# A change to a kernel

A Trainium2 kernel in raw Bass. Each change is traced through the code before it is run; then its result is given, and at the end why.

## The inputs

From the reference program:

~~~python
D_MODEL = 1024
BATCH = 1
SEQ = 256
DEPTH = 2
PLE_DIM = 256
N_MIXERS = 2
D_FF = 2816
FFN_HALF = 0.5
MLA_HEADS = 16
MLA_Q_RANK = 512
MLA_KV_RANK = 256
MLA_NOPE = 64
MLA_ROPE = 32
MLA_V = 64
ROPE_THETA = 10000.0
FOX_HEADS = 16
FOX_HEAD_DIM = 64
Q_BLOCK = 128
EPS = 1e-6
N_MLA_LAYERS = (DEPTH + N_MIXERS - 1) // N_MIXERS
N_FOX_LAYERS = DEPTH // N_MIXERS
DEPTH_2 = 1
BRANCH_W = D_MODEL // 2
POOL_WINDOWS = (2, 4, 8, 16)
N_POOL_GROUPS = len(POOL_WINDOWS)
POOL_GROUP_W = BRANCH_W // N_POOL_GROUPS
DILATED_GROUPS = ((128, 1), (512, 4), (2048, 16))
N_ATT_GROUPS = len(DILATED_GROUPS)
HEAD_DIM = 64
HEADS_PER_GROUP = BRANCH_W // HEAD_DIM
N_ATT_HEADS = N_ATT_GROUPS * HEADS_PER_GROUP
QKV_W = N_ATT_HEADS * HEAD_DIM
NUM_BUCKETS = 32
MAX_DISTANCE = 1024
IN_W = 2 * BRANCH_W + 3 * QKV_W + BRANCH_W + 2 * D_MODEL
RMS_EPS = 1e-6
NEG_INF = -1e30
_drawn_inputs = setup_inputs
def setup_inputs(seed=0):
    out = dict(first_inputs(seed))
    for name, value in second_inputs(seed + 1).items():
        if name != "x":
            out[name + "_2"] = value
    return out
def setup_inputs(seed=0):
    import zlib
    import numpy as np
    out = dict(_drawn_inputs(seed))
    spreads = {}
    factors = {'mla_g_q_lat': 3.292,
     'mla_g_qn': 3.404,
     'mla_g_kn': 3.43,
     'fox_g_qn': 3.068,
     'fox_g_kn': 2.706,
     'norm_gain_2': 3.971,
     'b_gate_2': 28.701,
     'rel_bias_2': 4.641,
     'pool_scale_2': 3.137}
    for name, (base, spread) in spreads.items():
        noise = np.random.default_rng([zlib.crc32(name.encode()), seed]).standard_normal(out[name].shape)
        drawn = base * np.exp(spread * noise) if base else spread * noise
        out[name] = __import__('jax').numpy.asarray(drawn.astype(out[name].dtype))
    for name, factor in factors.items():
        out[name] = (out[name] * factor).astype(out[name].dtype)
    return out
~~~

## The kernel

This version passes the check below. Parts that the changes do not touch are left out, as marked.

~~~python
from contextlib import ExitStack
import numpy as np
import concourse.bass as bass
from concourse import mybir
F32 = mybir.dt.float32
F32R = mybir.dt.float32r
BF16 = mybir.dt.bfloat16
I32 = mybir.dt.int32
ALU = mybir.AluOpType
ACT = mybir.ActivationFunctionType
AX = mybir.AxisListType.X
P = 128
S = 256
NT = S // P
D = 1024
DK = D // P
# ... lines 17 to 19 left out
H = 16
QR, KVR, ROPE, NOPE = 512, 256, 32, 64
DQ = NOPE + ROPE
LAT = QR + KVR + ROPE
HD = 64
# ... lines 25 to 27 left out
RING = 4
GC = 2048
NEG = -1.0e30
# ... lines 31 to 37 left out
B2_FILL = [0, 1, 2, 3, 4, 5, 6, 7, 8, 9, 10, 12, 14, 16, 17, 19]
B2_POOL, B2_MIX, B2_YAT, B2_YBT, B2_PA, B2_PB, B2_OUT = 11, 13, 15, 18, 20, 22, 24
B2_QKV = [(1, 2, 3), (4, 5, 6), (7, 8, 9)]
RES, RUN = 4, 64
UNITS = [(0, n) for n in range(4)] + [(1, n) for n in range(2)] + [(2, n) for n in range(2)]
NU = len(UNITS)
U_FILLS = (2 * NU, 2 * NU, 2 * NU, NU)
# ... lines 45 to 49 left out
def plan():
    sizes = {
        "norm": (0, 0, (1, 1, 1, 1), (4, 4, 4, 4)),
        "ffn": (33, 13, (6, 5, 0, 0), (6, 5, 0, 0)),
# ... lines 54 to 62 stand in the diff
             ("fox", "fox"), ("n6", "norm"), ("f3", "ffn_p"), ("n7", "norm"), ("p1", "ple"), ("n8", "norm"),
             ("b2", "b2")]
    g = q = 0
    f, r = [0] * 4, [0] * 4
    at = {}
    for name, kind in order:
        at[name] = (g, q, tuple(f), tuple(r))
# ... lines 70 to 72 left out
        r = [a + b for a, b in zip(r, dr)]
# ... lines 74 to 80 stand in the diff
S_FILL = 10
OT_READS = tuple(HEADS["mla"][1][b] + H for b in range(4))
OT_FILLS = tuple(HEADS["mla"][0][b] + (H // 2, H // 2, H, H)[b] for b in range(4))
# ... lines 84 to 101 stand in the diff
            return ctx.enter_context(nc.semaphore(name))
        top = [0]
        def sb(name, shape, dt=F32):
            n = int(np.prod(shape[1:])) * (2 if dt == BF16 else 4)
            t = nc.alloc_sbuf_tensor_at(name, list(shape), dt, offset=BASE + top[0])
            top[0] += (n + 31) // 32 * 32
            return t
        BASE = (nc.sbuf_base + 63) // 64 * 64
        raw = sb("raw", [P, RING, GC])
        wh = sb("wh", [P, RING, GC], F32R)
        wl = sb("wl", [P, RING, GC], F32R)
        h = sb("h", [P, NT, D])
        hn = sb("hn", [P, NT, D])
        x_at = top[0]
        xh = sb("xh", [P, DK, S], F32R)
        xl = sb("xl", [P, DK, S], F32R)
        ident = sb("ident", [P, P])
# ... lines 119 to 124 stand in the diff
        tab = sb("tab", [P, 2, NT, 4, 16])
        ssq = sb("ssq", [P, NT])
        rstd = sb("rstd", [P, NT])
        rstdp = sb("rstdp", [P, NT])
# ... lines 129 to 134 left out
        nmx = sb("nmx", [P, NT, NH2])
        rs = sb("rs", [P, NT, NH2])
        rin = sb("rin", [P, NT, NH2])
        bf = sb("bf", [P, H])
        mxp = sb("mxp", [P, 2, NT])
        fl = sb("fl", [P, 3, NT, H])
# ... lines 141 to 143 left out
            def x(name, shape, dt=F32, offset=None):
                n = int(np.prod(shape[1:])) * (2 if dt == BF16 else 4)
                o = at[0] if offset is None else offset
                at[0] = max(at[0], o + (n + 31) // 32 * 32)
                return nc.alloc_sbuf_tensor_at(name, list(shape), dt, offset=XB + o)
# ... lines 149 to 190 left out
        x = region()
# ... lines 192 to 206 stand in the diff
        zl = x("zl", [P, DK, S], F32R)
        gts = x("gts", [P, NT, 2 * D])
        o_g = (2 * 3 * NT * 512 + 2 * DK * S) * 4
        bands = x("bands", [P, 2, 4, S], offset=o_g)
        u = x("u", [P, NT, 512], offset=o_g + 8 * 1024)
        plT = x("plT", [P, 4, S], offset=o_g + 12 * 1024)
        wp = x("wp", [P, 4, P], offset=o_g + 16 * 1024)
# ... lines 214 to 219 stand in the diff
        bg = x("bg", [P, 4, 512], offset=o_t + 8 * 1024)
# ... lines 221 to 235 left out
        s_b = hn[:, 1, :].rearrange("p (t n) -> p t n", t=NT)
        acc_t = ctx.enter_context(nc.psum_tensor("acc", [P, NT, 2, 512], F32))
        M = ctx.enter_context(nc.psum_tensor("misc", [P, 4, 512], F32))
# ... lines 239 to 245 stand in the diff
        x_in = [sem(f"x_in{t}") for t in range(NT)]
# ... lines 247 to 250 left out
        oh_done = sem("oh_done")
        p_in = sem("p_in")
        raw_in = [sem(f"raw_in{i}") for i in range(RING)]
# ... lines 254 to 259 left out
        w_used = sem("w_used")
        acc_ready = sem("acc_ready")
        acc_read = [sem(f"acc_read{i}") for i in range(2)]
        m_ready = [sem(f"m_ready{i}") for i in range(4)]
        m_read = [sem(f"m_read{i}") for i in range(4)]
# ... lines 265 to 267 left out
        rstd_done = sem("rstd_done")
# ... lines 269 to 283 left out
        forget_exp = sem("forget_exp")
# ... lines 285 to 292 stand in the diff
        table_wide = sem("table_wide")
        angles = sem("angles")
        sines = sem("sines")
        v_step = sem("v_step")
# ... lines 297 to 304 stand in the diff
        combine_in = sem("combine_in")
# ... lines 306 to 312 left out
        def acc_reads(q):
            return 2 * (q // 2) + 2
        def tile_ready(eng, q, t, g, i=0, di=0):
            if t == 0 or g is None:
                eng.wait_ge(acc_ready, q + 1 + di * i)
            else:
                eng.wait_ge(w_used, g + 1 + 2 * di * i)
# ... lines 320 to 449 left out
        OH = {"mla": 0, "fox": 4, "b2": 4 + PAIRS}
        @block.tensor
        def _(pe):
# ... lines 453 to 464 left out
            def open_m(b, reads):
                if reads:
                    pe.wait_ge(m_read[b], reads)
            def products(dst, hi, lo, rhs_h, rhs_l, first, last):
                pe.matmul(dst, hi, rhs_h, start=first, stop=False)
                pe.matmul(dst, hi, rhs_l, start=False, stop=False)
                return pe.matmul(dst, lo, rhs_h, start=False, stop=last)
            def tall_group(g, q, ah_, al_, k0, kts, n, first, last, x_wait=None):
                s = g % RING
                for k in range(kts):
                    if x_wait:
                        for t in range(NT):
                            x_wait(t, k0 + k)
                    for t in range(NT):
                        mm = products(acc(q, t)[:, 0:n], ah_[:, k0 + k, t * P:(t + 1) * P],
                                      al_[:, k0 + k, t * P:(t + 1) * P],
                                      wh[:, s, k * n:(k + 1) * n], wl[:, s, k * n:(k + 1) * n],
                                      first and k == 0, last and k == kts - 1)
                        if last and t == 0 and k == kts - 1:
                            mm.then_inc(acc_ready, 1)
                mm.then_inc(w_used, 1)
# ... lines 486 to 531 left out
            def turn(b, cols, src, rows=P, m=ident):
                return pe.transpose(M[0:rows, b, cols], src, m[:, :])
# ... lines 534 to 542 left out
            def turn_h(name, r):
                def work():
                    rows_ready(pe, r, 0)
                    turn_rows(name, 0)
                return work
# ... lines 548 to 752 left out
            def even(i):
# ... lines 754 to 763 left out
                if 0 <= j < PAIRS:
                    fill = q + fox_fill(2 if j < PAIRS // 2 else 5)
                    if j % (PAIRS // 2) == 0:
                        pe.wait_ge(acc_read[fill % 2], acc_reads(fill))
                    pe.wait_ge(m_read[2], hr[2] + 2 * j + 1)
# ... lines 769 to 797 stand in the diff
                    for lane in range(2):
                        pe.wait_ge(fox_exp, 2 * j + lane + 1)
                        open_m(2 + lane, hr[2 + lane] + (2 * j, probs_at(j))[lane])
                        for n in range(3):
# ... lines 802 to 813 stand in the diff
                for k in range(2):
                    w = fox_group(n) + k
                    wait_group(g + w)
                    for half in range(2):
                        for j in range(2 * half, 2 * half + 2):
                            for t in range(NT):
# ... lines 820 to 823 left out
                                if t == 0 and k == 1 and j == 3:
                                    mm.then_inc(acc_ready, 1)
# ... lines 826 to 852 stand in the diff
                if t == NT - 1 and j % 2:
# ... lines 854 to 873 stand in the diff
                if i < NU:
                    grp, n = UNITS[i]
                    for c in B2_QKV[grp][0:2]:
                        fill = q + B2_FILL[c]
                        pe.wait_ge(acc_read[fill % 2], acc_reads(fill))
                    heads_ = [2 * n] if grp == 0 else [4 * n, 4 * n + 2]
                    for b in range(2):
                        open_m(b, r[b] + 2 * i)
                        for m, head in enumerate(heads_):
                            for t in range(NT):
                                o = (2 * m + t) * P
                                mm = turn(b, slice(o, o + P), qkv_of(b, grp, t, head, P))
                        mm.then_inc(m_ready[b], 1)
                if i:
# ... lines 888 to 894 stand in the diff
            def odd(i):
# ... lines 896 to 908 left out
# ... lines 909 to 916 stand in the diff
                        for m in range(2 if grp == 0 else 4):
                            lane, head = m % 2, (2 if grp == 0 else 4) * n + m
                            w = P if grp == 0 else 2 * P
                            dst = M[:, 2, t * w + m * HD:t * w + m * HD + HD]
# ... lines 921 to 930 left out
            def attend(w):
                i = (w - U_FIRST) // 2
                if 0 <= i <= NU:
                    (odd if (w - U_FIRST) % 2 else even)(i)
# ... lines 935 to 941 left out
            for c in range(len(B2_CHUNKS)):
# ... lines 943 to 947 left out
                for k in range(2):
                    w = 2 * c + k
                    wait_group(g + w)
# ... lines 951 to 956 stand in the diff
# ... lines 957 to 962 left out
                    mm.then_inc(acc_ready, 1)
# ... lines 964 to 993 left out
        def _(act):
# ... lines 995 to 1018 left out
            def split_to(n):
                for g in range(done[0], min(n, NGROUPS)):
                    split(g)
                done[0] = max(done[0], min(n, NGROUPS))
# ... lines 1023 to 1048 left out
            def scaled(r, t):
                act.wait_ge(rstd_done, NT * r + t + 1)
                return rstd[:, t:t + 1]
# ... lines 1052 to 1219 left out
            hf, hr = HEADS["fox"]
            def even(i):
                if i < PAIRS:
# ... lines 1223 to 1234 stand in the diff
                    act.wait_ge(m_ready[3], hf[3] + probs_at(j) + 1)
# ... lines 1236 to 1254 stand in the diff
                    if n == 0 and t:
                        split_to(g + 5)
                    tile_ready(act, fill, t, g + w + 1)
                    if c < 4:
# ... lines 1259 to 1261 left out
                        act.activation(sqf[:, m % 2, t, :], acc(fill, t), ACT.Square,
                                       scale=scaled(5, t)).then_inc(heads_sq, 1)
                    else:
                        act.activation(vf[:, t, 512 * (c - 4):512 * (c - 3)], acc(fill, t), ACT.Copy,
                                       scale=rstd[:, t:t + 1]).then_inc(acc_read[fill % 2], 1)
                    if n == 0:
# ... lines 1268 to 1284 stand in the diff
            ple("p1", "n7", 7, "n8", 8)
            g, q, f, r = PLAN["b2"]
            hf = HEADS["b2"][0]
            def even(i):
                if i < NU:
                    n = 256 if UNITS[i][0] == 0 else 512
                    act.wait_ge(m_ready[0], hf[0] + 2 * i + 1)
                    act.activation(qT2[:, 0:n], M[:, 0, 0:n], ACT.Copy, scale=HD ** -0.5).then_inc(m_read[0], 1)
# ... lines 1293 to 1295 left out
            def odd(i):
                if i < NU:
                    grp, n = UNITS[i]
                    for lane in range(2):
                        act.wait_ge(max_done, H + 2 * i + lane + 1)
                        for m in range(2 if grp == 0 else 4):
# ... lines 1302 to 1306 left out
                            e = act.activation(pr2[:, lane, cols], pr2[:, lane, cols], ACT.Exp,
                                               bias=nmx[:, t, j:j + 1], accum_out=rs[:, t, j:j + 1])
                        e.then_inc(exp_done, 1)
            def attend(w):
                i = (w - U_FIRST) // 2
# ... lines 1312 to 1318 stand in the diff
# ... lines 1319 to 1373 left out
        def _(dve):
            done = [2]
            steps = [0]
            def link(ins):
                steps[0] += 1
                ins.then_inc(v_step, 1)
                dve.wait_ge(v_step, steps[0])
# ... lines 1381 to 1398 left out
            def split_to(n):
                for g in range(done[0], min(n, NGROUPS)):
                    split(g)
                done[0] = max(done[0], min(n, NGROUPS))
# ... lines 1403 to 1413 left out
            def scaled(r, t):
                dve.wait_ge(rstd_done, NT * r + t + 1)
                return rstd[:, t:t + 1]
# ... lines 1417 to 1442 left out
            def head_constants():
                dve.memset(headg[:, 1:4], 1.0).then_inc(v_step, 1)
# ... lines 1445 to 1454 stand in the diff
            def rope_tables():
# ... lines 1456 to 1712 left out
            def scale_heads(m):
                n = m + m // 2
                fill = q + fox_fill(n)
                if n == 0:
                    dve.wait_ge(acc_read[fill % 2], acc_reads(fill))
                for t in range(NT):
                    dve.wait_ge(heads_rstd, 8 + 2 * m + t + 1)
                    o = heads3((qf, kf)[m % 2][:, t, 512 * (m // 2):512 * (m // 2) + 512], HD)
                    e = dve.tensor_tensor(o, o if n == 0 else heads3(acc(fill, t), HD),
                                          hrs[:, t, 8 * (m % 2):8 * (m % 2) + 8].unsqueeze(2).to_broadcast([P, 8, HD]),
                                          ALU.mult)
                    if n:
                        e.then_inc(acc_read[fill % 2], 1)
            def even(i):
                if i < PAIRS:
                    dve.wait_ge(m_ready[1], hf[1] + 2 * i + 1)
                    dve.tensor_scalar(kTf[:, :], M[:, 1, 0:S], headg[:, 3:4], None, ALU.mult).then_inc(m_read[1], 1)
                j = i - 2
                if 0 <= j < PAIRS:
                    dve.wait_ge(m_ready[2], hf[2] + 2 * j + 2)
                    dve.wait_ge(rin_done, H + j + 1)
                    dve.tensor_tensor(hn[:, :, j * P:(j + 1) * P].rearrange("p t (l d) -> p t l d", l=2),
                                      M[:, 2, 0:2 * P].rearrange("p (t l d) -> p t l d", t=NT, l=2),
# ... lines 1736 to 1764 stand in the diff
                    dve.tensor_copy(pTf[:, 0, :], M[:, 2, 0:3 * P]).then_inc(m_read[2], 1)
# ... lines 1766 to 1805 stand in the diff
            g, q, _, _ = PLAN["b2"]
            hf, hr = HEADS["b2"]
            def even(i):
                if i < NU:
                    n = 256 if UNITS[i][0] == 0 else 512
                    dve.wait_ge(m_ready[1], hf[1] + 2 * i + 1)
# ... lines 1812 to 1815 left out
            def odd(i):
# ... lines 1817 to 1839 left out
                if i:
                    grp, n = UNITS[i - 1]
                    w = P if grp == 0 else 2 * P
                    dve.wait_ge(m_ready[2], hf[2] + 2 * i)
# ... lines 1844 to 1846 left out
            def attend(w):
                i = (w - U_FIRST) // 2
# ... lines 1849 to 1855 stand in the diff
                nm, sm = groups(nmx[:, :, :]), groups(rs[:, :, :])
# ... lines 1857 to 1860 left out
                dve.wait_ge(m_read[2], hr[2] + 2 * NU)
# ... lines 1862 to 1874 left out
            for c, (what, j) in enumerate(B2_CHUNKS):
                fill = q + B2_FILL[c]
# ... lines 1877 to 1891 stand in the diff
# ... lines 1892 to 1954 left out
        def _(pool):
            steps = [0]
            def link(ins):
                steps[0] += 1
                ins.then_inc(p_step, 1)
                pool.wait_ge(p_step, steps[0])
# ... lines 1961 to 2015 left out
            for j in range(NRUN):
                pool.dma_start(scratch[:, j, :, :], bass.AP(compact, 128 * j, [[TAB, H8], [0, RUN], [1, 128]]))\
# ... lines 2018 to 2029 stand in the diff
                    o = hrs[:, t, 8 * (c % 2):8 * (c % 2) + 8]
                    link(pool.tensor_scalar(o, hss[:, t, 8 * (c % 2):8 * (c % 2) + 8], 1.0 / HD, EPS,
                                            ALU.mult, ALU.add))
# ... lines 2033 to 2063 stand in the diff
                    pool.wait_ge(m_ready[2 * t + b], PLAN["n8"][2][2 * t + b] + 1)
            pool.wait_ge(h_out, 16)
            for n in range(2):
                pool.dma_start(h[RUN * n:RUN * n + RUN, :, :],
                               bass.AP(h_d, n * D, [[RES * D, RUN], [2 * D, NT], [1, D]])).then_inc(hp_in, 16)
# ... lines 2069 to 2136 left out
    at = np.arange(S) % RES * RUN + np.arange(S) // RES
# ... lines 2138 to 2174 left out
~~~

## The check

Each version is built for the chip and then run in the instruction-level simulator with its race detector on. The run must end, and the outputs must be finite and agree with the reference within bounds. A version can fail by a data race, a semaphore race, a deadlock, NaN or inf, wrong values, a read of memory that it has not written, or a refusal by the build. The simulator fills memory that was never written with NaN and refuses most reads of bytes that still belong to an earlier tile. The race detector takes semaphore waits and drains, with what follows from them, as order. Queue order serves between TensorE's matmuls and transposes, except in the row-tile case below; on another engine it does not order a compute instruction's write after an earlier compute instruction's read, whatever the distance. It also counts as data races, when nothing orders them, two engines on one PSUM bank and 32-partition quadrant, reads included; two matmuls from different row tiles of one tiling mode into one bank and quadrant; and two Pool instructions in which different Q7 cores both read or both write the same 16 partitions, the cores being counted from each operand's start partition. A wait on an engine's compute instruction covers its earlier compute instructions. Most reads of SBUF or PSUM bytes last written under another tensor's name are refused, padding included.

## Change 1, to the kernel above

~~~diff
--- before.py
+++ after.py
@@ -54,9 +54,10 @@
         "ffn_t": (33, 13, (6, 5, 0, G3), (6, 5, 0, G3)),
         "ffn_p": (33, 13, (6, 5, 1, 0), (6, 5, 1, 0)),
         "mla": (14, 12 + H, (H // 2 + 2, H // 2 + 2, H + 2, H + 1), (H + 2, H + 2, H + 2, H + 1)),
-        "fox": (17, 9, (H, H, H, H + 1), (H, H, H, H + 1)),
+        "fox": (17, 9, (H, H, H, H + 3), (H, H, H, H + 3)),
         "ple": (5, 4, (0, 0, 0, 0), (0, 0, 0, 0)),
-        "b2": (40, 26, U_FILLS, U_FILLS),
+        "b2": (40, 26, tuple([n + 2 * (b == 3) for b, n in enumerate(U_FILLS)]),
+               tuple([n + 2 * (b == 3) for b, n in enumerate(U_FILLS)])),
     }
     order = [("n0", "norm"), ("f0", "ffn_t"), ("n1", "norm"), ("mla", "mla"), ("n2", "norm"),
              ("f1", "ffn_p"), ("n3", "norm"), ("p0", "ple"), ("n4", "norm"), ("f2", "ffn"), ("n5", "norm"),
@@ -74,7 +75,7 @@
     return at, g
 PLAN, NGROUPS = plan()
 def heads_at():
-    before = {"mla": (1, 1, 1, 0), "fox": (0, 0, 0, 2), "b2": (0, 0, 0, 0)}
+    before = {"mla": (1, 1, 1, 0), "fox": (0, 0, 0, 3), "b2": (0, 0, 0, 2)}
     return {n: tuple([a + b for a, b in zip(PLAN[n][x], before[n])] for x in (2, 3)) for n in before}
 HEADS = heads_at()
 TABLE_AT = (2, 4, 6)
@@ -84,18 +85,19 @@
 B2_END = tuple(HEADS["b2"][1][b] + U_FILLS[b] for b in range(4))
 PAIRS = H // 2
 FOX_CHUNKS = [0, 2, 4, 1, 3, 5]
-FOX_TURN = {4: (0, 1), 5: (2,), 6: (3,), 7: (4,), 8: (5,), 9: (6,), 10: (7,)}
-FOX_AT = {(7, 1): (0,), (8, 0): (1,), (8, 1): (2,), (9, 0): (3,), (9, 1): (4,), (10, 0): (5,), (10, 1): (6,),
-          (11, 0): (7,), (12, 1): (8,)}
-FOX_REST = 9
+FOX_TURN = {j + 3: j for j in range(PAIRS)}
+FOX_AT = {(7, 0): 0, (8, 0): 1, (8, 1): 2, (10, 0): 3, (10, 1): 4, (12, 0): 5, (12, 1): 6}
+FOX_REST = 7
+FOX_BLOCKS = ((0, 0), (1, 1), (1, 0))
+FOX_SPLITS = (9, 11, 13, 17)
 def fox_fill(n):
     return n + (n > 0)
 def fox_group(n):
     return 0 if n == 0 else 1 + 2 * n
 def probs_at(j):
-    return j + max(0, j - 2)
+    return j + max(0, j - 1)
 def turned_at(e):
-    return min(e - 1, PAIRS) + e - 4
+    return min(e - 1, PAIRS) + e - 3
 def build(nc, I, out):
     with ExitStack() as ctx:
         def sem(name):
@@ -119,6 +121,7 @@
         tri = sb("tri", [P, P])
         ones = sb("ones", [P, P])
         identb = sb("identb", [P, P], BF16)
+        nidentb = sb("nidentb", [P, P], BF16)
         causal = sb("causal", [P, 2 * P], BF16)
         gains = sb("gains", [P, 82])
         headg = sb("headg", [P, 4])
@@ -192,15 +195,16 @@
         qf = x("qf", [P, NT, D])
         kf = x("kf", [P, NT, D])
         vf = x("vf", [P, NT, D])
-        negc = x("negc", [P, NT, H, P])
-        diag = x("diag", [P, H, P])
+        decay = x("decay", [P, NT, H, P])
+        oh = x("oh", [P, DK, S], F32R)
         qTf = x("qTf", [P, S])
         kTf = x("kTf", [P, S])
         prf = x("prf", [P, 2, 2, 3 * P])
         pTf = x("pTf", [P, 2, 3 * P])
-        sqf = x("sqf", [P, 2, NT, 512])
+        ol = x("ol", [P, DK, S], F32R)
+        sqf = x("sqf", [P, 2, NT, 512], offset=8 * 1024 * 5 + 16 * 1024 - 8 * 1024 + 11 * 1024)
         crows = x("crows", [NT * H, P])
-        causal_n = x("causal_n", [P, P])
+        flT = x("flT", [H, S])
         x = region()
         qkv = x("qkv", [P, 2, 3, NT, 512])
         zh = x("zh", [P, DK, S], F32R)
@@ -214,6 +218,7 @@
         pr2 = x("pr2", [P, 2, 512])
         pT2 = x("pT2", [P, 2, 512])
         win = x("win", [P, 2, 1024])
+        prow = pr2[0:1, 0, 0:S]
         o_t = o_g + 16 * 1024 + 4 * P * 4
         yah = x("yah", [P, 4, S], F32R, offset=o_t)
         yal = x("yal", [P, 4, S], F32R, offset=o_t + 4 * S * 4)
@@ -239,7 +244,6 @@
         scratch = nc.dram_tensor("bias_by_offset", (H8, NRUN, RUN, 128), F32, kind="Internal")
         compact = nc.dram_tensor("bias_table", (H8, TAB), F32, kind="Internal")
         decay_d = nc.dram_tensor("decay_rows", (NT, H, P), F32, kind="Internal")
-        rstd_d = nc.dram_tensor("rstd_by_token", (S,), F32, kind="Internal")
         h_d = nc.dram_tensor("h_by_token", (S, D), F32, kind="Internal")
         def acc(q, t):
             return acc_t[:, t, q % 2, :]
@@ -285,8 +289,6 @@
         forget_in = sem("forget_in")
         decay_out = sem("decay_out")
         decay_in = sem("decay_in")
-        decay_mask = sem("decay_mask")
-        fox_max = sem("fox_max")
         fox_exp = sem("fox_exp")
         const_ready = sem("const_ready")
         table_out = sem("table_out")
@@ -297,8 +299,6 @@
         p_step = sem("p_step")
         win_in = [sem(f"win_in{i}") for i in range(2)]
         bg_in = sem("bg_in")
-        rstd_out = sem("rstd_out")
-        rstdp_in = sem("rstdp_in")
         h_out = sem("h_out")
         hp_in = sem("hp_in")
         b2_small = sem("b2_small")
@@ -769,29 +769,32 @@
                     pe.wait_ge(m_read[3], hr[3] + probs_at(j) + 1)
                     for lane in range(2):
                         v = vf[:, :, (2 * j + lane) * HD:(2 * j + lane + 1) * HD]
-                        for t, blocks in enumerate((((0, 0),), ((1, 0), (2, 1)))):
+                        for t, blocks in enumerate((((0, 0),), ((1, 1), (2, 0)))):
                             for n, (col, kt) in enumerate(blocks):
                                 mm = pe.matmul(M[:, 2, t * P + lane * HD:t * P + (lane + 1) * HD],
                                                pTf[:, lane, col * P:(col + 1) * P], v[:, kt, :],
                                                start=n == 0, stop=n == len(blocks) - 1)
                     mm.then_inc(m_ready[2], 1)
                 if i in FOX_TURN:
+                    j = FOX_TURN[i]
                     open_m(3, hr[3] + turned_at(i))
-                    for n, j in enumerate(FOX_TURN[i]):
-                        pe.wait_ge(m_read[2], hr[2] + 2 * j + 2)
-                        for t in range(NT):
-                            mm = turn(3, slice(n * S + t * P, n * S + (t + 1) * P), hn[:, t, j * P:(j + 1) * P])
+                    pe.wait_ge(m_read[2], hr[2] + 2 * j + 2)
+                    for t in range(NT):
+                        mm = turn(3, slice(t * P, (t + 1) * P), hn[:, t, j * P:(j + 1) * P])
                     mm.then_inc(m_ready[3], 1)
             def odd(i):
                 if i < PAIRS:
                     for b in range(2):
                         pe.wait_ge(m_read[b], hr[b] + 2 * i + 1)
-                    for t, w in enumerate((P, S)):
+                    for lane in range(2):
+                        pe.matmul(M[:, lane, 0:S], nidentb[:, :],
+                                  causal[:, P:2 * P].unsqueeze(1).to_broadcast([P, NT, P]), start=True, stop=False)
+                    for n, (t, kt) in enumerate(FOX_BLOCKS):
                         for lane in range(2):
                             rows = slice(lane * HD, (lane + 1) * HD)
-                            mm = pe.matmul(M[:, lane, t * P:t * P + w], qTf[rows, t * P:(t + 1) * P], kTf[rows, 0:w],
-                                           start=True, stop=True)
-                            if t:
+                            mm = pe.matmul(M[:, lane, n * P:(n + 1) * P], qTf[rows, t * P:(t + 1) * P],
+                                           kTf[rows, kt * P:(kt + 1) * P], start=t != kt, stop=True)
+                            if n == 2:
                                 mm.then_inc(m_ready[lane], 1)
                 j = i - 1
                 if 0 <= j < PAIRS:
@@ -802,12 +805,21 @@
                             mm = turn(2 + lane, slice(n * P, (n + 1) * P), prf[:, j % 2, lane, n * P:(n + 1) * P])
                         mm.then_inc(m_ready[2 + lane], 1)
             def attend(at):
-                for n in FOX_AT.get(at, ()):
+                if at in FOX_AT:
+                    n = FOX_AT[at]
                     (odd if n % 2 else even)(n // 2)
             first_fill("n5", 5, g, q)
             open_acc(q + 1)
             wait_group(g + 2)
-            tall_group(g + 2, q + 1, xh, xl, 0, DK, H, True, True)
+            s = (g + 2) % RING
+            for k in range(DK):
+                w = slice(k * H, (k + 1) * H)
+                mm = pe.matmul(acc(q + 1, 0)[0:H, 0:S], wh[:, s, w], xh[:, k, :], start=k == 0, stop=False)
+                if k == DK - 1:
+                    mm.then_inc(acc_ready, 1)
+                pe.matmul(acc(q + 1, 0)[0:H, 0:S], wh[:, s, w], xl[:, k, :], start=False, stop=False)
+                mm = pe.matmul(acc(q + 1, 0)[0:H, 0:S], wl[:, s, w], xh[:, k, :], start=False, stop=k == DK - 1)
+            mm.then_inc(w_used, 1)
             for n in range(1, 6):
                 fill = q + fox_fill(n)
                 open_acc(fill)
@@ -826,27 +838,34 @@
                         if half:
                             mm.then_inc(w_used, 1)
                         attend((w, half))
-                    if n == 1 and k == 0:
-                        pe.wait_ge(forget_in, 2)
-                        open_m(3, r[3])
-                        pe.matmul(M[:, 3, 0:H], tri[:, :], fl[:, 2, 0, :], start=True, stop=True)
-                        pe.matmul(M[:, 3, H:2 * H], ones[:, :], fl[:, 2, 0, :], start=True, stop=False)
-                        pe.matmul(M[:, 3, H:2 * H], tri[:, :], fl[:, 2, 1, :], start=False,
-                                  stop=True).then_inc(m_ready[3], 1)
-                    if n == 1 and k == 1:
-                        pe.wait_ge(m_read[3], r[3] + 1)
-                        turn(3, slice(0, P), fl[:, 0, :, :].rearrange("p t h -> p (t h)"), NT * H).then_inc(m_ready[3], 1)
+                        if (w, half) == (3, 0):
+                            pe.wait_ge(acc_read[(q + 1) % 2], acc_reads(q + 1))
+                            open_m(3, r[3])
+                            for t in range(NT):
+                                mm = pe.transpose(M[:, 3, t * H:(t + 1) * H], flT[:, t * P:(t + 1) * P],
+                                                  ident[0:H, 0:H])
+                            mm.then_inc(m_ready[3], 1)
+                        if (w, half) == (4, 1):
+                            pe.wait_ge(forget_in, 2)
+                            open_m(3, r[3] + 1)
+                            pe.matmul(M[:, 3, 0:H], tri[:, :], fl[:, 2, 0, :], start=True, stop=True)
+                            pe.matmul(M[:, 3, H:2 * H], ones[:, :], fl[:, 2, 0, :], start=True, stop=False)
+                            pe.matmul(M[:, 3, H:2 * H], tri[:, :], fl[:, 2, 1, :], start=False,
+                                      stop=True).then_inc(m_ready[3], 1)
+                        if (w, half) == (5, 0):
+                            open_m(3, r[3] + 2)
+                            turn(3, slice(0, P), fl[:, 0, :, :].rearrange("p t h -> p (t h)"), NT * H)\
+                                .then_inc(m_ready[3], 1)
             def o_rows(j, t):
                 s = (g + 13 + j // 2) % RING
-                if t == 0 or j < 5:
+                if t == 0:
                     wait_group(g + 13 + j // 2)
-                    e = min(i for i in FOX_TURN if j in FOX_TURN[i])
-                    pe.wait_ge(m_read[3], hr[3] + turned_at(e) + 1)
+                    pe.wait_ge(m_read[3], hr[3] + turned_at(j + 3) + 1)
                 for n in range(2):
                     if j == 0:
                         open_tile(q + 7 + n, t)
                     w = slice((j % 2) * D + n * 512, (j % 2) * D + (n + 1) * 512)
-                    mm = products(acc(q + 7 + n, t), xh[:, j, t * P:(t + 1) * P], xl[:, j, t * P:(t + 1) * P],
+                    mm = products(acc(q + 7 + n, t), oh[:, j, t * P:(t + 1) * P], ol[:, j, t * P:(t + 1) * P],
                                   wh[:, s, w], wl[:, s, w], j == 0, j == DK - 1)
                     if j == DK - 1 and t == 0:
                         mm.then_inc(acc_ready, 1)
@@ -854,20 +873,19 @@
                     mm.then_inc(w_used, 1)
             for n in range(FOX_REST, 2 * PAIRS + 3):
                 (odd if n % 2 else even)(n // 2)
-                if n >= 10:
-                    o_rows((n - 10) // 2, (n - 10) % 2)
-            o_rows(4, 1)
-            o_rows(5, 0)
+                if n >= 8:
+                    o_rows((n - 8) // 2, (n - 8) % 2)
             even(PAIRS + 2)
             o_rows(6, 0)
             o_rows(7, 0)
-            for j in (5, 6, 7):
-                if j == 7:
-                    turn_h("n6", 6)()
-                o_rows(j, 1)
+            o_rows(5, 1)
+            o_rows(6, 1)
+            turn_h("n6", 6)()
+            o_rows(7, 1)
             ffn("f3", "n6", 6, "n7", 7, with_p=1)
             ple("p1", "n7", 7, "n8", 8)
             g, q, f, r = PLAN["b2"]
+            hr = HEADS["b2"][1]
             def qkv_of(n, grp, t, head, w):
                 return qkv[:, grp % 2, n, t, head * HD:head * HD + w]
             def even(i):
@@ -888,7 +906,7 @@
                     j = i - 1
                     for lane in range(2):
                         pe.wait_ge(exp_done, 2 * j + lane + 1)
-                        open_m(2 + lane, r[2 + lane] + (2 - lane) * j)
+                        open_m(2 + lane, hr[2 + lane] + (2 - lane) * j)
                         for m in range(4):
                             mm = turn(2 + lane, slice(m * P, m * P + P), pr2[:, lane, m * P:m * P + P])
                         mm.then_inc(m_ready[2 + lane], 1)
@@ -909,8 +927,8 @@
                 if i:
                     j = i - 1
                     grp, n = UNITS[j]
-                    pe.wait_ge(m_read[2], r[2] + 2 * j + 1)
-                    pe.wait_ge(m_read[3], r[3] + j + 1)
+                    pe.wait_ge(m_read[2], hr[2] + 2 * j + 1)
+                    pe.wait_ge(m_read[3], hr[3] + j + 1)
                     fill = q + B2_FILL[B2_QKV[grp][2]]
                     pe.wait_ge(acc_read[fill % 2], acc_reads(fill))
                     for t in range(NT):
@@ -951,6 +969,22 @@
                     tall_group(g + w, q + B2_FILL[c], zh, zl, 4 * k, 4, 512, k == 0, k == 1,
                                ready if c == 0 else None)
                     attend(w)
+                    if w == 1:
+                        pe.wait_ge(rstd_done, NT * 9)
+                        open_m(3, r[3])
+                        by_rest = ident[:, :].rearrange("p (j a) -> p a j", a=RES)
+                        for n in range(NT):
+                            dst = M[0:1, 3, n * P:(n + 1) * P].rearrange("p (a t j) -> p a t j", a=2, t=NT)
+                            for t in range(NT):
+                                mm = pe.matmul(dst[:, :, t, :], rstd[:, t:t + 1], by_rest[:, 2 * n:2 * n + 2, :],
+                                               start=True, stop=True)
+                        mm.then_inc(m_ready[3], 1)
+                    if w == 2:
+                        open_m(3, r[3] + 1)
+                        for n in range(NT):
+                            mm = pe.matmul(M[:, 3, n:n + 1], prow[:, n * P:(n + 1) * P], ones[0:1, 0:1],
+                                           start=True, stop=True)
+                        mm.then_inc(m_ready[3], 1)
                 if c == 10:
                     fill = q + B2_POOL
                     open_acc(fill)
@@ -1223,12 +1257,9 @@
                     act.wait_ge(m_ready[0], hf[0] + 2 * i + 1)
                     act.activation(qTf[:, :], M[:, 0, 0:S], ACT.Copy, scale=headg[:, 2:3]).then_inc(m_read[0], 1)
                 if i in FOX_TURN:
-                    js = FOX_TURN[i]
+                    j = FOX_TURN[i]
                     act.wait_ge(m_ready[3], hf[3] + turned_at(i) + 1)
-                    act.wait_ge(w_used, g + (12 if i == 4 else 13))
-                    act.activation(xh[:, js[0]:js[-1] + 1, :],
-                                   M[:, 3, 0:len(js) * S].rearrange("p (k n) -> p k n", n=S),
-                                   ACT.Copy).then_inc(oh_done, len(js))
+                    act.activation(oh[:, j, :], M[:, 3, 0:S], ACT.Copy).then_inc(oh_done, 1)
             def odd(i):
                 j = i - 1
                 if 0 <= j < PAIRS:
@@ -1236,19 +1267,27 @@
                     act.activation(pTf[:, 1, :], M[:, 3, 0:3 * P], ACT.Copy).then_inc(m_read[3], 1)
                 if i < PAIRS:
                     for lane in range(2):
-                        act.wait_ge(fox_max, 2 * i + lane + 1)
+                        act.wait_ge(m_read[lane], hr[lane] + 2 * i + 2)
                         for t, (a, b) in enumerate(((0, P), (P, 3 * P))):
                             part = prf[:, i % 2, lane, a:b]
-                            e = act.activation(part, part, ACT.Exp, bias=nmx[:, t, 2 * i + lane:2 * i + lane + 1],
+                            e = act.activation(part, part, ACT.Exp, scale=-1.0, bias=nmx[:, t, 2 * i + lane:2 * i + lane + 1],
                                                accum_out=rs[:, t, 2 * i + lane:2 * i + lane + 1])
                         e.then_inc(fox_exp, 1)
             def attend(at):
-                for n in FOX_AT.get(at, ()):
+                if at in FOX_AT:
+                    n = FOX_AT[at]
                     (odd if n % 2 else even)(n // 2)
             for n, c in enumerate(FOX_CHUNKS):
                 w, fill = fox_group(n), q + fox_fill(n)
                 for k in range(2 if n else 0):
                     split_to(g + w + k + 3)
+                    if n == 1 and k == 0:
+                        act.wait_ge(m_read[3], r[3] + 1)
+                        act.activation(fl[:, 1, :, :], fl[:, 0, :, :], ACT.Abs).then_inc(forget_exp, 1)
+                        act.wait_ge(forget_exp, 1)
+                        act.activation(fl[:, 1, :, :], fl[:, 1, :, :], ACT.Exp, scale=-1.0).then_inc(forget_exp, 1)
+                        act.wait_ge(forget_exp, 2)
+                        act.activation(fl[:, 1, :, :], fl[:, 1, :, :], ACT.Ln, bias=1.0).then_inc(forget_exp, 1)
                     for half in range(2):
                         attend((w + k, half))
                 for t in range(NT):
@@ -1268,17 +1307,10 @@
                         if t == 0:
                             act.wait_ge(acc_read[q % 2], acc_reads(q - 2))
                         act.activation(qf[:, t, 0:512], acc(q, t), ACT.Copy).then_inc(acc_read[q % 2], 1)
-                if n == 0:
-                    act.wait_ge(acc_read[(q + 1) % 2], acc_reads(q + 1))
-                    act.activation(fl[:, 1, :, :], fl[:, 0, :, :], ACT.Abs).then_inc(forget_exp, 1)
-                    act.wait_ge(forget_exp, 1)
-                    act.activation(fl[:, 1, :, :], fl[:, 1, :, :], ACT.Exp, scale=-1.0).then_inc(forget_exp, 1)
-                    act.wait_ge(forget_exp, 2)
-                    act.activation(fl[:, 1, :, :], fl[:, 1, :, :], ACT.Ln, bias=1.0).then_inc(forget_exp, 1)
             for n in range(FOX_REST, 2 * PAIRS + 5):
                 (odd if n % 2 else even)(n // 2)
-                if n in (10, 13):
-                    split_to(g + 16 + (n == 13))
+                if n in FOX_SPLITS:
+                    split_to(g + 16 + FOX_SPLITS.index(n))
             split_to(g + 19)
             norm("n6", 6)
             ffn("f3", 6)
@@ -1312,7 +1344,7 @@
                 if 0 <= i <= NU:
                     (odd if (w - U_FIRST) % 2 else even)(i)
             def scaledp(t):
-                act.wait_ge(rstdp_in, 32)
+                act.wait_ge(m_read[3], HEADS["b2"][1][3])
                 return rstdp[:, t:t + 1]
             for c, (what, j) in enumerate(B2_CHUNKS):
                 fill = q + B2_FILL[c]
@@ -1445,10 +1477,11 @@
                 link(dve.memset(headg[:, 0:1], DQ ** -0.5))
                 steps[0] += 1
                 dve.wait_ge(v_step, steps[0])
-                for n, scale in enumerate((DQ ** -0.5, 1.0, HD ** -0.5, 1.0)):
+                for n, scale in enumerate((DQ ** -0.5, 1.0, -HD ** -0.5, 1.0)):
                     rows = HD if n < 2 else P
                     link(dve.tensor_scalar(headg[0:rows, n:n + 1], hraw[0:rows, n:n + 1], scale, None, ALU.mult))
                 link(dve.tensor_copy(identb[:, :], ident[:, :]))
+                link(dve.tensor_scalar(nidentb[:, :], ident[:, :], -1.0, None, ALU.mult))
                 dve.memset(causal[:, 0:P], 0.0)
                 link(dve.tensor_copy(causal[:, P:2 * P], causal_f[:, :]))
                 link(dve.memset(rb[32:33, :], NEG))
@@ -1736,29 +1769,27 @@
                                       rin[:, :, 2 * j:2 * j + 2].unsqueeze(3).to_broadcast([P, NT, 2, HD]),
                                       ALU.mult).then_inc(m_read[2], 1)
                 if i in FOX_TURN:
-                    js = FOX_TURN[i]
-                    dve.wait_ge(oh_done, OH["fox"] + js[-1] + 1)
-                    dve.tensor_tensor(xl[:, js[0]:js[-1] + 1, :],
-                                      M[:, 3, 0:len(js) * S].rearrange("p (k n) -> p k n", n=S),
-                                      xh[:, js[0]:js[-1] + 1, :].bitcast(F32), ALU.subtract).then_inc(m_read[3], 1)
+                    j = FOX_TURN[i]
+                    dve.wait_ge(oh_done, OH["fox"] + j + 1)
+                    dve.tensor_tensor(ol[:, j, :], M[:, 3, 0:S], oh[:, j, :].bitcast(F32), ALU.subtract)\
+                       .then_inc(m_read[3], 1)
             def odd(i):
                 if i < PAIRS:
                     if i >= 2:
                         dve.wait_ge(m_ready[3], hf[3] + probs_at(i - 2) + 1)
-                    if i % 4 == 0:
-                        dve.wait_ge(decay_mask, i // 4 + 1)
+                    if i == 0:
+                        dve.wait_ge(decay_in, 16 * NT)
                     for lane in range(2):
                         head = 2 * i + lane
                         dve.wait_ge(m_ready[lane], hf[lane] + 2 * i + 2)
                         pv = prf[:, i % 2, lane, :]
-                        dve.tensor_tensor_reduce(pv[:, 0:P], M[:, lane, 0:P], diag[:, head, :], 1.0, -3.0e38,
-                                                 ALU.add, ALU.max, mxp[:, lane, 0:1])
+                        dve.tensor_tensor_reduce(pv[:, 0:P], M[:, lane, 0:P], decay[:, 1, head, :], 1.0, 3.0e38,
+                                                 ALU.add, ALU.min, nmx[:, 0, head:head + 1])
                         dve.tensor_tensor_reduce(pv[:, P:3 * P].rearrange("p (t k) -> p t k", t=NT),
                                                  M[:, lane, P:3 * P].rearrange("p (t k) -> p t k", t=NT),
-                                                 negc[:, :, head, :], 1.0, -3.0e38,
-                                                 ALU.add, ALU.max, mxp[:, lane, 1:2]).then_inc(m_read[lane], 1)
-                        dve.wait_ge(m_read[lane], hr[lane] + 2 * i + 2)
-                        dve.tensor_scalar(nmx[:, :, head], mxp[:, lane, :], -1.0, None, ALU.mult).then_inc(fox_max, 1)
+                                                 decay[:, :, head, :], 1.0, 3.0e38,
+                                                 ALU.add, ALU.min, nmx[:, 1, head:head + 1])\
+                           .then_inc(m_read[lane], 1)
                 j = i - 1
                 if 0 <= j < PAIRS:
                     dve.wait_ge(m_ready[2], hf[2] + 2 * j + 1)
@@ -1766,40 +1797,46 @@
                     dve.wait_ge(fox_exp, 2 * j + 2)
                     dve.reciprocal(rin[:, :, 2 * j:2 * j + 2], rs[:, :, 2 * j:2 * j + 2]).then_inc(rin_done, 1)
             def attend(at):
-                for n in FOX_AT.get(at, ()):
+                if at in FOX_AT:
+                    n = FOX_AT[at]
                     (odd if n % 2 else even)(n // 2)
             split_to(g + 5)
             sum_heads(0)
+            dve.wait_ge(w_used, g + 3)
+            dve.tensor_copy(flT[:, :], acc(q + 1, 0)[0:H, 0:S]).then_inc(acc_read[(q + 1) % 2], NT)
+            scale_heads(0)
+            dve.wait_ge(m_ready[3], f[3] + 1)
             for t in range(NT):
-                tile_ready(dve, q + 1, t, g + 2)
-                dve.scalar_tensor_tensor(fl[:, 0, t, :], acc(q + 1, t)[:, 0:H], scaled(5, t), bf[:, :],
-                                         ALU.mult, ALU.add).then_inc(acc_read[(q + 1) % 2], 1)
-            scale_heads(0)
-            dve.wait_ge(forget_exp, 3)
-            for t in range(NT):
-                dve.scalar_tensor_tensor(fl[:, 2, t, :], fl[:, 0, t, :], 0.0, fl[:, 1, t, :],
-                                         ALU.min, ALU.subtract).then_inc(forget_in, 1)
+                e = dve.scalar_tensor_tensor(fl[:, 0, t, :], M[:, 3, t * H:(t + 1) * H], scaled(5, t), bf[:, :],
+                                             ALU.mult, ALU.add)
+            e.then_inc(m_read[3], 1)
             for n in range(1, 6):
                 m = n - n // 3
                 for k in range(2):
                     w = fox_group(n) + k
+                    attend((w, 0))
                     split_to(g + w + 3)
-                    if n == 1 and k == 1:
-                        dve.wait_ge(m_ready[3], f[3] + 1)
-                        dve.tensor_scalar(fl[:, 0, :, :], M[:, 3, 0:2 * H].rearrange("p (t h) -> p t h", t=NT), -1.0,
-                                          None, ALU.mult).then_inc(m_read[3], 1)
-                    for half in range(2):
-                        attend((w, half))
-                if n == 1:
-                    dve.wait_ge(m_ready[3], f[3] + 2)
-                    dve.tensor_copy(crows[:, :], M[0:NT * H, 3, 0:P]).then_inc(m_read[3], 1)
+                    if w == 3:
+                        dve.wait_ge(forget_exp, 3)
+                        for t in range(NT):
+                            dve.scalar_tensor_tensor(fl[:, 2, t, :], fl[:, 0, t, :], 0.0, fl[:, 1, t, :],
+                                                     ALU.min, ALU.subtract).then_inc(forget_in, 1)
+                    if w == 4:
+                        dve.wait_ge(m_ready[3], f[3] + 2)
+                        dve.tensor_copy(fl[:, 0, :, :], M[:, 3, 0:2 * H].rearrange("p (t h) -> p t h", t=NT))\
+                           .then_inc(m_read[3], 1)
+                    if w == 5:
+                        dve.wait_ge(m_ready[3], f[3] + 3)
+                        dve.tensor_copy(crows[:, :], M[0:NT * H, 3, 0:P]).then_inc(m_read[3], 1)
+                    attend((w, 1))
                 if n % 3 < 2:
                     sum_heads(m)
+                    split_to(g + w + 4)
                     scale_heads(m)
             for n in range(FOX_REST, 2 * PAIRS + 5):
                 (odd if n % 2 else even)(n // 2)
-                if n in (10, 13):
-                    split_to(g + 16 + (n == 13))
+                if n in FOX_SPLITS:
+                    split_to(g + 16 + FOX_SPLITS.index(n))
             matrix_out(g + 13, q + 7, 6, "n6")
             ffn("f3", 6, "n7")
             ple("p1", "n7", 7, "n8")
@@ -1849,7 +1886,6 @@
                 if 0 <= i <= NU:
                     (odd if (w - U_FIRST) % 2 else even)(i)
             def scaledp(t):
-                dve.wait_ge(rstdp_in, 32)
                 return rstdp[:, t:t + 1]
             def combine():
                 groups = lambda ap: ap.rearrange("p t (g h) -> p t g h", g=G3)
@@ -1877,15 +1913,24 @@
                 for k in range(2):
                     w = 2 * c + k
                     split_to(g + w + 3)
+                    if w == 1:
+                        dve.wait_ge(m_ready[3], hf[3] - 1)
+                        dve.tensor_copy(prow, M[0:1, 3, 0:S]).then_inc(m_read[3], 1)
+                    if w == 2:
+                        dve.wait_ge(m_ready[3], hf[3])
+                        dve.tensor_copy(rstdp[:, :], M[:, 3, 0:NT]).then_inc(m_read[3], 1)
+                        dve.wait_ge(m_read[3], hr[3])
+                        for t in range(NT):
+                            dve.tensor_scalar(u[:, t, :], acc(q + B2_FILL[0], t), rstdp[:, t:t + 1], None, ALU.mult)\
+                               .then_inc(acc_read[(q + B2_FILL[0]) % 2], 1)
                     attend(w)
                     if w == B2_COMBINE:
                         combine()
                     if k == 1:
                         for t in range(NT):
-                            if what in ("k", "a_in"):
+                            if what == "k":
                                 tile_ready(dve, fill, t, g + w)
-                                dve.tensor_scalar(qkv[:, j % 2, 1, t, :] if what == "k" else u[:, t, :],
-                                                  acc(fill, t), scaledp(t), None, ALU.mult)\
+                                dve.tensor_scalar(qkv[:, j % 2, 1, t, :], acc(fill, t), scaledp(t), None, ALU.mult)\
                                    .then_inc(acc_read[fill % 2], 1)
                             elif what == "g":
                                 tile_ready(dve, fill, t, g + w)
@@ -2018,12 +2063,6 @@
                     .then_inc(table_wide, 16)
             for r in range(2, 6):
                 norm(r)
-            def mask_decay(half):
-                heads = slice(8 * half, 8 * half + 8)
-                by_head = causal_n[:, :].unsqueeze(1).to_broadcast([P, 8, P])
-                pool.tensor_tensor(diag[:, heads, :], negc[:, 0, heads, :], by_head, ALU.add)
-                pool.tensor_tensor(negc[:, 1, heads, :], negc[:, 1, heads, :], by_head, ALU.add)\
-                    .then_inc(decay_mask, 1)
             for c in range(4):
                 for t in range(NT):
                     pool.wait_ge(heads_ss, 8 + 2 * c + t + 1)
@@ -2033,31 +2072,18 @@
                     link(pool.tensor_tensor(o, o, mhalf[:, 0:8], ALU.pow))
                     pool.tensor_scalar(o, o, rstd[:, t:t + 1], None, ALU.mult).then_inc(heads_rstd, 1)
                 if c == 0:
-                    link(pool.tensor_tensor(causal_n[:, :], tri[:, :], ident[:, :], ALU.subtract))
-                    link(pool.tensor_scalar(causal_n[:, :], causal_n[:, :], NEG, None, ALU.mult))
                     pool.wait_ge(m_read[3], HEADS["fox"][1][3])
                     pool.dma_start(decay_d[:, :, :], crows[:, :]).then_inc(decay_out, 16)
                     pool.wait_ge(decay_out, 16)
-                    pool.dma_start(negc[:, :, :, :], bass.AP(decay_d, 0, [[0, P], [1, NT * H * P]]))\
-                        .then_inc(decay_in, 16)
-                if c == 1:
-                    pool.wait_ge(decay_in, 16)
-                    mask_decay(0)
-                if c == 3:
-                    mask_decay(1)
+                    for n in range(NT):
+                        pool.dma_start(decay[:, n, :, :], bass.AP(decay_d, (1 - n) * H * P, [[0, P], [1, H * P]]))\
+                            .then_inc(decay_in, 16)
             pool.wait_ge(m_ready[3], PLAN["n6"][2][3])
             pool.dma_start(p_n[:, :, :], I["p"][1, 0].rearrange("(t p) n -> p t n", p=P)).then_inc(p_in, 16)
             for r in range(6, 9):
                 norm(r)
             q = PLAN["b2"][1]
             hr = HEADS["b2"][1]
-            pool.wait_ge(rstd_done, NT * 9)
-            pool.dma_start(bass.AP(rstd_d, 0, [[1, P], [P, NT]]), rstd[:, :],
-                           allow_slow_non_contiguous=True).then_inc(rstd_out, 16)
-            pool.wait_ge(rstd_out, 16)
-            for n in range(2):
-                pool.dma_start(rstdp[RUN * n:RUN * n + RUN, :], bass.AP(rstd_d, n, [[RES, RUN], [2, NT]]),
-                               allow_slow_non_contiguous=True).then_inc(rstdp_in, 16)
             pool.dma_start(bass.AP(h_d, 0, [[D, P], [P * D, NT], [1, D]]), h[:, :, :]).then_inc(h_out, 16)
             for t in range(NT):
                 for b in range(2):
~~~

### Trace

1. Hunks in order.
- `plan`: bank 3 of `fox` goes to H+3, bank 3 of `b2` gains 2.
- `heads_at`: `before` becomes 3 for fox bank 3 and 2 for b2 bank 3.
- Schedule tables: `FOX_TURN`, `FOX_AT`, `FOX_REST` 7, `FOX_BLOCKS`, `FOX_SPLITS`, `probs_at`, `turned_at`.
- SBUF: `nidentb`, `decay`, `oh`, `ol`, `sqf` at an offset, `flT`, `prow`. Removed: `negc`, `diag`, `causal_n`, and the DRAM tensor `rstd_d`.
- Semaphores `decay_mask`, `fox_max`, `rstd_out`, `rstdp_in` removed.
- PE: mask matmuls through `nidentb`, block order, forget gate transposed, small groups moved to (3,0), (4,1), (5,0), `o_rows` on `oh`/`ol`, and the `rstdp` permutation in b2.
- ACT: negated Exp, forget gate moved to n == 1, one turn at a time.
- DVE: min reduce, the `flT` copy ahead of the chunk loop, `fl` and `crows` writes at w = 3, 4, 5, and `prow`/`rstdp`.
- Pool: mask and rstd DMAs removed, `decay` DMAs added.

2. Bank 3 counts in fox. Three early fills, 8 probability fills and 8 turns give 19 = H+3. `probs_at(j)`: probabilities of j are turned in odd(j+1), after turns at even(3)..even(j+1), which is j-1 of them. For j = 0, 1, 2, 7 the formula gives 0, 1, 3, 13, matching j plus the turns. `turned_at(3)` = 2+0, after probabilities 0 and 1. `turned_at(10)` = 8+7 = 15, the last. The counts agree.

3. Signs. `headg[:, 2:3]` carries -HD**-0.5, so PSUM holds -qk. `nidentb` times `causal[:, P:2P]` adds +1e30 on masked keys. `fl[:, 0]` is now the cumulative sum C rather than -C, so the sum is -(qk - C_k). The min of it is minus the maximum score, and `scale=-1.0, bias=nmx` gives exp(s - max). `decay` slot n holds key tile 1-n. Columns 0:P use slot 1 (key 0), and P:3P use slots 0, 1 (keys 1, 0), as `FOX_BLOCKS` has it. The value matmul uses `((1, 1), (2, 0))`. The signs and block order hold.

4. Do the written bits survive? The mask matmul starts over 0:S. Blocks (0,0) and (1,1) have start False, so by the bits alone they add. Block (1,0) starts in 2P:3P and clears only bits, as the Trainium skill's PSUM page says, and nothing accumulates in the bank afterwards. Closed for the bits.

5. Does `sqf` overlap `ol`? qf, kf, vf end at 24K, decay at 40K, oh at 48K, qTf/kTf at 50K, prf at 56K, pTf at 59K, ol at 67K. The `sqf` offset is 40+16-8+11 = 59K, so the overlap is exact. The first `ol` write is in even(3), at (12,1). The last `sqf` use is `sum_heads(3)` at n = 4. `scale_heads(3)` waits `heads_rstd`, which Pool raises after `heads_ss`, so the read is ordered before the write.

6. Forget gate, first trips. PE puts the [16, 256] product in `acc(q+1, 0)` and raises `w_used` to g+3. DVE waits `w_used, g + 3`, copies to `flT` and raises `acc_read` by 2. PE at (3,0) waits on that and transposes into bank 3. That is fill f+1. DVE, past `scale_heads(0)`, waits `f[3] + 1`, writes `fl[:, 0]` and makes read r+1. ACT at n = 1, k = 0 waits `r[3] + 1` and runs Abs, Exp, Ln with waits between the dependent steps. DVE at w == 3 waits `forget_exp, 3` and raises `forget_in` to 2. PE at (4,1) makes fill f+2. DVE at w == 4 reads it as r+2. No cycle so far.

7. Where is the third read? `if w == 5:` holds the `crows` copy that makes r+3. `w = fox_group(n) + k` with `fox_group(n) = 1 + 2 * n` gives w = 3, 4 for n = 1 and w = 5, 6 for n = 2. So DVE copies `crows` only inside n = 2. The removed code copied it under `if n == 1:`, ahead of the `sum_heads(m)` of that trip.

8. What does DVE need to finish n = 1? 1 % 3 = 1 < 2 and m = 1, so it runs `sum_heads(1)`, `split_to(g + 8)` and `scale_heads(1)`. The last waits `heads_rstd, 8 + 2 * m + t + 1`, that is 11 for t = 0.

9. Who raises `heads_rstd` to 11? Pool's loop `for c in range(4)` raises it twice per c: 9 and 10 in c = 0, 11 and 12 in c = 1. Between them, `if c == 0:` has `pool.wait_ge(m_read[3], HEADS["fox"][1][3])`. That value is PLAN's r[3] plus 3, because `before` for fox bank 3 is now 3.

10. Can anything else supply the third `m_read[3]`? The next reader of bank 3 is the ACT copy of `pTf[:, 1, :]` in odd(1), n = 3, at (10,0). PE fills that only after `open_m(3, hr[3] + 0)`, which needs the same count, so it is later in any case. PE's fill f+3 is made at (5,0), but a fill does not raise `m_read`. The count stays at r+2.

11. The cycle: DVE at the end of n = 1 waits for `heads_rstd` 11. Pool waits in c = 0 for `m_read[3]` r+3. DVE produces r+3 only at w == 5, behind that wait. DVE executes its stream in order, so timing cannot break the cycle.

12. Remaining places. `FOX_AT` starts at (7,0), beyond the stall. In b2, `rstd` row by permuted `ident` gives `prow` on partition 0, then a K = 1 matmul against `ones[0:1, 0:1]` gives `rstdp`. The counts r[3]+1 and r[3]+2 match `before` = 2. `flT` transposes use `ident[0:H, 0:H]`, a legal 16-row operand. `nidentb` is written by a linked DVE op among the constants; PE's constant wait is in left-out lines. The `p_n` location is left out too.

13. Weighing: the printed lines before the stall show no unordered access, and the sign and count rewrites hold. The cycle between Pool's c = 0 wait and DVE's `scale_heads(1)` is certain on every schedule. The expected failure is that the run never gets past the second fox chunk.

Verdict before the run: it deadlocks (chance of passing: 3 in 100).

### Result

The version deadlocked.

~~~text
DeadlockException: Deadlock detected!
simulate(): machine quiescent with 12 timeline(s) still parked — deadlock:
  Core 0: ACT waits for PE, PE waits for ACT.
  The program has branches, so an instruction said to be still to come may never run.
  Core 0: ACT is stuck at I-7495 (Activation, kernel.py:1258): m_ready0 (Sem129) is 34 and must be >= 35. PE I-3797 (Matmult, kernel.py:533) would add 1, but comes 15 instructions after I-3781, where PE is stuck; 37 more instructions would add to it.
  Core 0: PE is stuck at I-3781 (EventSemaphore, just before kernel.py:469): acc_read1 (Sem128) is 72 and must be >= 74. ACT I-7558 (Activation, kernel.py:1304) would add 1, but comes 38 instructions after I-7495, where ACT is stuck; 41 more instructions would add to it.
  Core 0: DVE is stuck at I-9353 (TensorTensor, kernel.py:1754): heads_rstd (Sem150) is 10 and must be >= 11. PL I-102
~~~

## Why change 1 failed

Another version passed the same check. Against the failing version:

~~~diff
--- before.py
+++ after.py
@@ -793,7 +793,7 @@
                         for lane in range(2):
                             rows = slice(lane * HD, (lane + 1) * HD)
                             mm = pe.matmul(M[:, lane, n * P:(n + 1) * P], qTf[rows, t * P:(t + 1) * P],
-                                           kTf[rows, kt * P:(kt + 1) * P], start=t != kt, stop=True)
+                                           kTf[rows, kt * P:(kt + 1) * P], start=t != kt, stop=n > 0)
                             if n == 2:
                                 mm.then_inc(m_ready[lane], 1)
                 j = i - 1
@@ -2071,7 +2071,7 @@
                                             ALU.mult, ALU.add))
                     link(pool.tensor_tensor(o, o, mhalf[:, 0:8], ALU.pow))
                     pool.tensor_scalar(o, o, rstd[:, t:t + 1], None, ALU.mult).then_inc(heads_rstd, 1)
-                if c == 0:
+                if c == 1:
                     pool.wait_ge(m_read[3], HEADS["fox"][1][3])
                     pool.dma_start(decay_d[:, :, :], crows[:, :]).then_inc(decay_out, 16)
                     pool.wait_ge(decay_out, 16)
~~~

The cycle is between DVE and Pool. The change moved the `crows` copy, now the third `m_read[3]` increment, from trip n = 1, where it stood ahead of `sum_heads(m)`, to `if w == 5:`. With `fox_group(n) = 1 + 2 * n`, w = 5 belongs to n = 2. Before that, DVE must finish `scale_heads(1)`, whose t = 0 wait is 8 + 2 + 0 + 1 = 11 on `heads_rstd`. Pool has raised 9 and 10 in c = 0, then sits in `if c == 0:` at `pool.wait_ge(m_read[3], HEADS["fox"][1][3])`, which is r[3] + 3. The 11 comes in c = 1, behind that wait.

The message shows DVE parked with `heads_rstd` at 10 and 11 needed. Its line is cut off before Pool's wait, so that half comes from the code. PE's `acc_read1` at 72, short of 74, is likely the two reads that `scale_heads(1)` never makes. ACT then waits for PE's next turn.

The repair's `if c == 1:` lets Pool post 11 and 12 first; DVE reaches w = 5 and copies `crows`, and the DMAs follow. That is a cure. The deciding rule comes from the code: each of these streams stops at a wait that only the other's later instruction can meet. A chip would hang too (not run there), since the Trainium skill's page on debugging hangs lists unsatisfiable semaphore waits as a cause.

The trace in hindsight. The forecast was right. Steps 7 to 11 decided it: w = 5 in n = 2, the wait for 11, Pool's wait on r + 3. The printed 10 and 11 match step 9.

Step 13 is false in "the run never gets past the second fox chunk". That holds for DVE, which parks in n = 1. ACT parks at the `qTf` copy of even(0), scheduled at (7, 0), and `fox_group(3)` is 7, so it is in the fourth chunk; PE is likely parked opening that chunk's fill. Step 12's "beyond the stall" for (7, 0) is false in the same way: it holds for DVE, but ACT reaches (7, 0) and parks there.

Step 4 left the `stop` flag of the n = 0 block unexamined; the passing version changes it, and this run stopped before reaching it, so its effect is not run. Step 12 named left-out lines for the constant wait and `p_n`. The passing version settles the doubts on signs, counts and the `sqf` overlap in the simulator.

To carry over. When a consumer's increment is moved to a later loop trip, list every wait its engine meets before the new place, and check that the engine waiting for the increment does not owe one of them from behind its own wait.
